# A change to a kernel

A Trainium2 kernel in raw Bass. Each change is traced through the code before it is run; then its result is given, and at the end why.

## The inputs

From the reference program:

~~~python
D_MODEL = 1024
BATCH = 1
SEQ = 2048
DEPTH = 1
MEM_LEN = 256
GLA_HEADS = 4
GLA_DK = D_MODEL // 16
GLA_DV = D_MODEL // 8
GLA_KW = GLA_HEADS * GLA_DK
GLA_WIDTH = GLA_HEADS * GLA_DV
GLA_GATE_RANK = 16
GLA_TAU = 16.0
GLA_CHUNK = 64
CONV_CH = D_MODEL // 4
CONV_WIDTH = 3
XA_HEADS = 4
XA_DH = D_MODEL // 16
XA_WIDTH = XA_HEADS * XA_DH
MIX_WIDTH = GLA_WIDTH + CONV_CH + XA_WIDTH
IN_SIZES = (GLA_KW, GLA_KW, GLA_WIDTH, GLA_WIDTH, GLA_GATE_RANK,
            CONV_CH, CONV_CH, CONV_CH, XA_WIDTH)
IN_COLS = sum(IN_SIZES)
D_FF = 4 * D_MODEL
LN_EPS = 1e-5
RMS_EPS = 1e-6
kernel_name = "hybrid_gla_shortconv_memxattn_deepnorm"
_drawn_inputs = setup_inputs
def setup_inputs(seed: int = 0) -> dict:
    key = jax.random.key(seed)
    ks = jax.random.split(key, 20)
    f32 = jnp.float32
    beta = (8.0 * DEPTH) ** -0.25
    def nrm(k, shape, scale):
        return jax.random.normal(k, shape, f32) * scale
    L = DEPTH
    return {
        "x": jax.random.normal(ks[0], (BATCH, SEQ, D_MODEL), f32),
        "mem": jax.random.normal(ks[1], (BATCH, MEM_LEN, D_MODEL), f32),
        "w_in": nrm(ks[2], (L, D_MODEL, IN_COLS), D_MODEL ** -0.5),
        "w_gate_up": nrm(ks[3], (L, GLA_GATE_RANK, GLA_KW), GLA_GATE_RANK ** -0.5),
        "b_gate": nrm(ks[4], (L, GLA_KW), 0.1),
        "conv_w": nrm(ks[5], (L, CONV_WIDTH, CONV_CH), CONV_WIDTH ** -0.5),
        "gla_norm_g": 1.0 + nrm(ks[6], (L, GLA_DV), 0.02),
        "w_mem_kv": nrm(ks[7], (L, D_MODEL, 2 * XA_WIDTH), D_MODEL ** -0.5),
        "w_out": nrm(ks[8], (L, MIX_WIDTH, D_MODEL), beta * MIX_WIDTH ** -0.5),
        "ln1_g": 1.0 + nrm(ks[9], (L, D_MODEL), 0.02),
        "ln1_b": nrm(ks[10], (L, D_MODEL), 0.02),
        "w_ff1": nrm(ks[11], (L, D_MODEL, D_FF), D_MODEL ** -0.5),
        "w_ff2": nrm(ks[12], (L, D_FF, D_MODEL), beta * D_FF ** -0.5),
        "ln2_g": 1.0 + nrm(ks[13], (L, D_MODEL), 0.02),
        "ln2_b": nrm(ks[14], (L, D_MODEL), 0.02),
    }
def setup_inputs(seed=0):
    import zlib
    import numpy as np
    out = dict(_drawn_inputs(seed))
    spreads = {}
    factors = {'b_gate': 6.1,
     'gla_norm_g': 22.899,
     'ln1_g': 2.734,
     'ln1_b': 2.766,
     'ln2_g': 7.522,
     'ln2_b': 7.883,
     'mem': 3.957,
     'w_mem_kv': 3.886}
    for name, (base, spread) in spreads.items():
        noise = np.random.default_rng([zlib.crc32(name.encode()), seed]).standard_normal(out[name].shape)
        drawn = base * np.exp(spread * noise) if base else spread * noise
        out[name] = __import__('jax').numpy.asarray(drawn.astype(out[name].dtype))
    for name, factor in factors.items():
        out[name] = (out[name] * factor).astype(out[name].dtype)
    return out
~~~

## The kernel

This version passes the check below. Parts that the changes do not touch are left out, as marked.

~~~python
from contextlib import ExitStack
import concourse.bass as bass
from concourse import mybir
F32 = mybir.dt.float32
F32R = mybir.dt.float32r
U8 = mybir.dt.uint8
ALU = mybir.AluOpType
ACT = mybir.ActivationFunctionType
AX_X = mybir.AxisListType.X
P = 128
BLK = 512
CH = 128
NCH = BLK // CH
LEVELS = [1, 2, 4, 8, 16, 32, 64]
DK, DV, HEADS = 64, 128, 4
RANK = 16
LN_EPS, RMS_EPS = 1e-5, 1e-6
ALPHA = 2.0 ** 0.25
TAU = 16.0
# ... lines 20 to 37 stand in the diff
    def three(dst, a_hi, a_lo, b_hi, b_lo, first, last, onto=False):
        pe.matmul(dst, a_hi, b_lo, start=first, stop=False, skip_group_check=onto)
        pe.matmul(dst, a_lo, b_hi, start=False, stop=False, skip_group_check=onto)
        return pe.matmul(dst, a_hi, b_hi, start=False, stop=last, skip_group_check=onto)
    return three
def hybrid_layer(nc, x, mem, w_in, w_gate_up, b_gate, conv_w, gla_norm_g, w_mem_kv, w_out,
                 ln1_g, ln1_b, w_ff1, w_ff2, ln2_g, ln2_b, normed, out):
    S, D = x.shape[1], x.shape[2]
    KT = D // P
    NBLK = S // BLK
# ... lines 48 to 54 left out
    win_v = w_in[0].rearrange("(k p) n -> p k n", p=P)
    wout_v = w_out[0].rearrange("(k p) n -> p k n", p=P)
    wkv_v = w_mem_kv[0].rearrange("(k p) n -> p k n", p=P)
    w1_v = w_ff1[0].rearrange("(k p) n -> p k n", p=P)
    w2_rows = w_ff2[0]
    COL_Q, COL_V, COL_G = 0, 512, 1024
# ... lines 61 to 75 stand in the diff
            return ctx.enter_context(nc.sbuf_tensor(name, shape, dt))
        def sem(name):
            return ctx.enter_context(nc.semaphore(name))
# ... lines 79 to 81 left out
        ident = sb("ident", [P, P])
        eps_ln = sb("eps_ln", [P, 1])
        stats = sb("stats", [P, 4, 2, 6])
# ... lines 85 to 90 left out
        ff.stats = sb("f_stats", [P, NT, 2, 6])
# ... lines 92 to 94 left out
        ones = sb("ones", [P, P])
# ... lines 96 to 99 left out
        with ExitStack() as expand:
# ... lines 101 to 115 left out
            with ExitStack() as early:
                early.enter_context(nc.sbuf_tensor("x_hi_first", [P, 3, 7, 512], F32R))
                x_ops2 = early.enter_context(nc.sbuf_tensor("x_ops2", [P, 2048], F32))
                early.enter_context(nc.sbuf_tensor("x_hi_rest", [P, 1536], F32))
                early.enter_context(nc.sbuf_tensor("x_lo_first", [P, 3, 7, 512], F32R))
                early.enter_context(nc.sbuf_tensor("x_lo_part", [P, 1560], F32))
# ... lines 122 to 125 left out
        with ExitStack() as contract:
            def contract_sb(name, shape, dt=F32):
                return contract.enter_context(nc.sbuf_tensor(name, shape, dt))
# ... lines 129 to 138 left out
        y_hi = sb("y_hi", [P, KT, BLK], F32R)
        y_lo = sb("y_lo", [P, KT, BLK], F32R)
        xT_hi = sb("xT_hi", [P, KT, BLK], F32R)
        xT_lo = sb("xT_lo", [P, KT, BLK], F32R)
# ... lines 143 to 148 stand in the diff
        k_dec = sb("k_dec", [P, BLK])
        b_last = sb("b_last", [P, 2, NCH])
        decay_last = sb("decay_last", [P, 2, NCH])
# ... lines 152 to 154 left out
        q_dec = sb("q_dec", [P, BLK])
        state = sb("state", [P, 2, 2, DV])
        oT = sb("oT", [P, 2, BLK])
        rr = sb("rr", [P, 2, BLK])
        with ExitStack() as at_gin:
            xq_low = at_gin.enter_context(nc.sbuf_tensor("xq_low", [P, 2, BLK], F32R))
        gin = sb("gin", [P, 2, BLK])
        with ExitStack() as at_y_raw:
            lowT = at_y_raw.enter_context(nc.sbuf_tensor("lowT", [6 * RANK, BLK], F32R))[:, :]
        y_raw = sb("y_raw", [P, 2, BLK])
        xy_raw = sb("xy_raw", [P, 2, BLK])
# ... lines 166 to 168 left out
        probs = xpT[:, 0, 0:2 * CH]
        mkT = sb("mkT", [P, 2, M], F32R)
        mv = sb("mv", [P, 2, 256])
        mem_rows = [v_rows[:, 2 * m:2 * m + 2, :].rearrange("p a n -> p (a n)") for m in range(2)]
        kv_raw = [raw[:, 0, :], raw[:, 1, :], y_raw.rearrange("p a n -> p (a n)"), xy_raw.rearrange("p a n -> p (a n)")]
# ... lines 174 to 179 stand in the diff
        rms_g = few[:, 26:27]
        eps_rms = few[:, 27:28]
        w_gate_raw = gin[0:6 * RANK, 0, P:P + 256]
        low_raw = gin[:, 0, 0:KT * RANK].rearrange("p (k n) -> p k n", k=KT)
        mask_f = gin[:, 1, 0:384].rearrange("p (l n) -> p l n", l=6)
        main_banks = ctx.enter_context(nc.psum_tensor("main", [P, RING, 512], F32))
        main = [main_banks[:, i, :] for i in range(RING)]
        sc_banks = ctx.enter_context(nc.psum_tensor("sc", [P, 2, 512], F32))
        sc = [sc_banks[:, i, :] for i in range(2)]
        ob = ctx.enter_context(nc.psum_tensor("ob", [P, 512], F32))
        aux = ctx.enter_context(nc.psum_tensor("aux", [P, 512], F32))
        raw_landed = [sem(f"raw_landed{i}") for i in range(RAW)]
        hi_done, lo_done, row_used = sem("hi_done"), sem("lo_done"), sem("row_used")
        main_done = sem("main_done")
        main_free = [sem(f"main_free{i}") for i in range(RING)]
        sc_done = [sem(f"sc_done{i}") for i in range(2)]
        sc_free = [sem(f"sc_free{i}") for i in range(2)]
        ob_done, ob_free = sem("ob_done"), sem("ob_free")
        aux_done, aux_free = sem("aux_done"), sem("aux_free")
# ... lines 199 to 205 left out
        small_landed, const_done, const_step = sem("small_landed"), sem("const_done"), sem("const_step")
        xt_hi_done = sem("xt_hi_done")
        low_hi_done, low_split, gate_hi = sem("low_hi_done"), sem("low_split"), sem("gate_hi")
# ... lines 209 to 215 stand in the diff
        act_step, dve_step = sem("act_step"), sem("dve_step")
        ff.banks, ff.main_banks, ff.sc_banks = [sc[0], sc[1], ob, aux], main_banks, sc_banks
        ff.main, ff.xg_banks = main, [[sc[0], sc[1]], [ob, aux]]
# ... lines 219 to 225 left out
        ff.sem, ff.raw, ff.w_hi, ff.w_lo, ff.ident, ff.eps_ln = sem, raw, w_hi, w_lo, ident, eps_ln
        ff.hi_done, ff.lo_done, ff.row_used = hi_done, lo_done, row_used
        ff.main_free, ff.main_done, ff.stored = main_free, main_done, stored
        ff.first_slot = 28 * NBLK + 4
        ff.h_dram = nc.dram_tensor("h_dram", (2, 7, 16, P, 512), F32, kind="Internal").ap()
        ff.t_dram = nc.dram_tensor("t_dram", (4, 16, P, 512), F32, kind="Internal").ap()
# ... lines 232 to 243 left out
        def turn(t, j):
            if isinstance(t, int) and t == 0 and j < 8:
                return j // 4
            return 7 * t - 1 + j // 4
# ... lines 248 to 260 left out
            def mark(self, ins):
                ins.then_inc(self.semaphore, 1)
                self.count += 1
            def settle(self):
                self.eng.wait_ge(self.semaphore, self.base + self.count)
# ... lines 266 to 387 left out
        def _(pe):
# ... lines 389 to 396 left out
            def column_quarter(t, j, q):
                if q == 0:
                    pe.wait_ge(lo_done, slot_n(t, j) + 1)
                    pe.wait_ge(main_free[j % 4], turn(t, j))
                hi = w_hi[:, j % RING, :].rearrange("p (k n) -> p k n", k=KT)
                lo = w_lo[:, j % RING, :].rearrange("p (k n) -> p k n", k=KT)
                for k in (2 * q, 2 * q + 1):
                    ins = three(main[j % 4][:, :], hi[:, k, :], lo[:, k, :], xT_hi[:, k, :], xT_lo[:, k, :],
                                k == 0, k == KT - 1)
                if q == 3:
                    ins.then_inc(main_done, 1)
# ... lines 408 to 410 left out
            def row_piece(t, j0, i, c, a_hi, a_lo, kt0):
                j = j0 + i
                if c == 0:
                    pe.wait_ge(lo_done, slot_n(t, j) + 1)
                if i == 0:
                    pe.wait_ge(main_free[c], turn(t, j0))
                hi = w_hi[:, j % RING, :].rearrange("p (k n) -> p k n", k=2)
                lo = w_lo[:, j % RING, :].rearrange("p (k n) -> p k n", k=2)
                tok = slice(P * c, P * c + P)
                for k in range(2):
                    ins = three(main[c][:, :], a_hi[:, kt0 + k, tok], a_lo[:, kt0 + k, tok], hi[:, k, :],
                                lo[:, k, :], i == 0 and k == 0, i == 3 and k == 1)
                if i == 3:
                    ins.then_inc(main_done, 1)
                elif c == 3:
                    ins.then_inc(row_used, 1)
            def output_piece(t, j0, i, c):
# ... lines 428 to 438 stand in the diff
            def score(t, hp, c):
                tok = slice(CH * c, CH * c + CH)
                if c == 0:
# ... lines 442 to 457 left out
                for part in range(2):
                    keys = slice(64 * part, 64 * part + 64)
                    for e in range(2):
                        head = slice(64 * e, 64 * e + 64)
# ... lines 462 to 464 left out
                            ins.then_inc(sc_done[e], 1)
            def attend(t, hp, c):
                tok = slice(CH * c, CH * c + CH)
# ... lines 468 to 490 stand in the diff
                        pe.wait_ge(main_free[i], turn(t, J_XQ) + 1)
                for e in range(2):
# ... lines 493 to 519 left out
            def mixer_block(t, with_out):
# ... lines 521 to 523 left out
                if with_out:
                    for piece in range(16):
# ... lines 526 to 531 stand in the diff
                for k in range(KT):
                    pe.matmul(aux[0:6 * RANK, :], low[:, k, :], xT_lo[:, k, :], start=k == 0, stop=False)
                    ins = pe.matmul(aux[0:6 * RANK, :], low[:, k, :], xT_hi[:, k, :], start=False, stop=k == KT - 1)
                ins.then_inc(aux_done, 1)
                for i in range(2):
                    column_tile(t, J_XQ + i)
                    aux_turn(t, AUX_GATE + i)
                    pe.matmul(aux[:, :], w_gate[:, P * i:P * i + P], lowT, start=True, stop=True
                              ).then_inc(aux_done, 1)
# ... lines 541 to 568 left out
                attend(t, 0, 0)
                done = 0
# ... lines 571 to 597 stand in the diff
                for b, bank in enumerate(banks):
                    for k in range(4):
                        src = mem_rows[m][:, P * (4 * b + k):P * (4 * b + k) + P]
# ... lines 601 to 643 left out
            pe.wait_ge(const_done, 2)
# ... lines 645 to 648 left out
            for piece in range(32):
                half, i, c = piece // 16, piece // 4 % 4, piece % 4
# ... lines 651 to 662 stand in the diff
            if isinstance(t, int) and t == 0 and j < 16:
                if 4 <= j < 8:
                    eng.wait_ge(main_done, j - 3 if j < 6 else 4)
                elif j >= 12:
# ... lines 667 to 679 stand in the diff
                if slot_n(t, j) in (2, 3):
                    act.wait_ge(kv_landed[j - 2], 16)
                    act.activation(w_hi[:, j, :], kv_raw[j], ACT.Copy).then_inc(hi_done, 1)
# ... lines 683 to 685 left out
                act.activation(w_hi[:, j % RING, :], raw[:, j % RAW, :], ACT.Copy).then_inc(hi_done, 1)
            def next_split(t, j):
                split(*following(t, j))
            def tile_done(t, j):
                act.wait_ge(main_done, slot_n(t, j) + 1)
            def xT_part(n, uses, b, j):
# ... lines 692 to 722 stand in the diff
                steps.settle()
                act.activation(rr[:, h, :], rr[:, h, :], ACT.Ln, bias=ones[:, 0:1]).then_inc(soft_ready, 1)
            def exponentials_q(t, hp):
                act.wait_ge(expo_ready, 4 * t + 2 * hp + 1)
                act.activation(q_lev[:, :, :], q_lev[:, :, :], ACT.Exp, scale=1.0 / TAU).then_inc(exp_ready, 1)
            def exponentials_k(t, hp):
                act.wait_ge(expo_ready, 4 * t + 2 * hp + 2)
# ... lines 730 to 734 left out
                if hp == 1:
                    act.wait_ge(ob_done, OB_USES * t + OB_GLA + 4)
# ... lines 737 to 768 stand in the diff
                act.activation(buf, buf, ACT.Exp, scale=-1.0).then_inc(gin_ready, 1)
# ... lines 770 to 777 stand in the diff
            def normalise(t, c, steps):
                act.wait_ge(ln_stats, 4 * (t - 1) + c + 1)
# ... lines 780 to 785 left out
                act.activation(rows[:, c, :], rows[:, c, :], ACT.Identity, scale=rstd[:, c:c + 1],
                               bias=nmean[:, c:c + 1]).then_inc(ln_out, 1)
            def mixer_block(t, with_out, steps):
# ... lines 789 to 853 left out
                for i in range(1, 4):
                    copy_tile(t, J_V + i, v_rows[:, i, :])
# ... lines 856 to 893 stand in the diff
            def mem_part(m, b):
                bank = (sc[b], (ob, aux)[b])[m]
# ... lines 896 to 899 left out
                act.activation(y_hi[:, 4 * b:4 * b + 4, P * m:P * m + P], bank.rearrange("p (k n) -> p k n", k=4),
                               ACT.Copy).then_inc(xt_hi_done, 1)
# ... lines 902 to 976 left out
        def _(dve):
# ... lines 978 to 982 left out
            def next_split(t, j):
                split(*following(t, j))
            def tile_done(t, j):
                dve.wait_ge(main_done, slot_n(t, j) + 1)
# ... lines 987 to 1022 left out
            def decayed(t, hp):
                for j in (J_Q + hp, J_K + hp):
                    dve.wait_ge(main_free[j % 4], turn(t, j) + 1)
                dve.wait_ge(exp_ready, 4 * t + 2 * hp + 1)
                for l, s in enumerate(LEVELS):
                    dst = q_lev[:, l, :].rearrange("p (n w) -> p n w", w=s)
                    dve.tensor_tensor(dst, dst, level_view(qT[:, hp, :], s)[:, :, s:2 * s], ALU.mult)
                dve.wait_ge(exp_ready, 4 * t + 2 * hp + 2)
                dve.tensor_tensor(gate[:, hp, :], qT[:, hp, :], kT[:, hp, :], ALU.mult)
                for l, s in enumerate(LEVELS[1:], 1):
                    dve.tensor_tensor(k_side(l), k_side(l), level_view(kT[:, hp, :], s)[:, :, 0:s], ALU.mult)
                dve.tensor_tensor(q_dec[:, :], q_dec[:, :], qT[:, hp, :], ALU.mult)
                dve.tensor_tensor(k_dec[:, :], k_dec[:, :], kT[:, hp, :], ALU.mult).then_inc(prep_ready, 1)
            def mask_scores(t, hp, c, steps):
                use = SC_USES * t + SC_FIRST + SC_GLA + 4 * hp + c + 1
                if isinstance(t, int) and t == 0 and hp == 0 and c == 0:
                    dve.wait_ge(const_done, 3)
                for e in range(2):
                    dve.wait_ge(sc_done[e], use)
                    steps.mark(dve.tensor_scalar(probs[:, CH * e:CH * e + CH], ident[:, :], sc[e][:, 448:449],
                                                 None, ALU.mult))
                steps.settle()
                steps.mark(dve.tensor_copy(level_view(probs[0:64, :], 64)[:, :, 64:128], sc_banks[0:64, :, 384:448]))
                for l, s in enumerate(LEVELS[:6]):
                    steps.settle()
                    dve.nop(nofuse=True)
                    dst = probs.rearrange("p (e n w) -> p e n w", e=2, w=2 * s)[:, :, :, s:2 * s]
                    mask = masks[:, l, :].rearrange("p (e n w) -> p e n w", e=2, w=s)
                    src = sc_banks[:, :, 64 * l:64 * l + 64].rearrange("p e (n w) -> p e n w", w=s)
                    if l < 5:
                        steps.mark(dve.copy_predicated(dst, mask, src))
                        continue
# ... lines 1055 to 1103 stand in the diff
                    steps.mark(dve.scalar_tensor_tensor(out=acc, in0=u[:, ch, w:w + BLK], scalar=taps[:, ch, w:w + 1],
                                                        in1=acc, op0=ALU.mult, op1=ALU.add))
# ... lines 1106 to 1112 stand in the diff
                if half == 0:
                    dve.wait_ge(res_landed[c], 16 * t)
                dst = rows[:, c, 512 * half:512 * half + 512]
                dve.scalar_tensor_tensor(out=dst, in0=dst, scalar=ALPHA, in1=main[c][:, :],
                                         op0=ALU.mult, op1=ALU.add).then_inc(main_free[c], 1)
            def statistics(t, j0, c, steps):
                dve.wait_ge(main_free[c], turn(t, j0) + 1)
# ... lines 1120 to 1125 left out
                dve.tensor_scalar(nmean[:, c:c + 1], mvar[:, c, 0:1], -1.0, None, ALU.mult).then_inc(ln_stats, 1)
            def query_low(t, i):
                dve.wait_ge(xq_hi_ready, 2 * t + i + 1)
                if t == 0:
# ... lines 1130 to 1136 stand in the diff
            def softmax_max(t, j, steps):
                for e in range(2):
                    dve.wait_ge(sc_done[e], SC_USES * t + SC_FIRST + SC_XA + 2 * j + 1)
# ... lines 1140 to 1142 left out
                dve.tensor_scalar(xnmax[:, :], xmax[:, :], -1.0, None, ALU.mult).then_inc(xmax_ready, 1)
# ... lines 1144 to 1151 left out
            def mixer_block(t, with_out, steps):
# ... lines 1153 to 1216 left out
                next_split(t, J_V + 2)
                update_state(t, 0, 0)
                mask_scores(t, 0, 1, steps)
# ... lines 1220 to 1266 stand in the diff
            dve.memset(state[:, :, :, :], 0.0)
            dve.memset(u[:, :, :], 0.0)
            def mem_part(m, b):
                dve.wait_ge(xt_hi_done, 2 * m + b + 1)
                dst = (slice(None), slice(4 * b, 4 * b + 4), slice(P * m, P * m + P))
                bank = (sc[b], (ob, aux)[b])[m]
                dve.tensor_tensor(y_lo[dst], bank.rearrange("p (k n) -> p k n", k=4), y_hi[dst].bitcast(F32),
                                  ALU.subtract).then_inc((sc_free[b], mem_free)[m], 1)
# ... lines 1275 to 1391 left out
    dst = ff.x_piece_of[at][:, :].rearrange("p (k a j n) -> p k a j n", k=2, a=2, j=2)
# ... lines 1393 to 1401 left out
        t0, c0 = 1024 + 512 * k + 256 * quarter, 512 * j + P * kt
# ... lines 1403 to 1416 left out
        act.activation(half, half, ACT.Identity, scale=ff.g1_col[:, 4 * j + kt:4 * j + kt + 1],
                       bias=ff.b1_col[:, 4 * j + kt:4 * j + kt + 1]).then_inc(ff.x_evac, 1)
def x_transposes(pe, ff, q):
    at = piece_set(q)
    banks = ff.xg_banks[q % 2]
    use = PIECE_USE[q]
    src = ff.x_piece_of[at][:, :].rearrange("p (t j n) -> p t j n", t=4, j=2)
# ... lines 1424 to 1432 left out
    at, kt = piece_set(q), q // 2 % 4
# ... lines 1434 to 1453 left out
    kt, tok = q // 2, slice(256 * (q % 2), 256 * (q % 2) + 256)
# ... lines 1455 to 1485 left out
    elif o in (0, 5, 6):
# ... lines 1487 to 1530 left out
    sem, acc = ff.sem, ff.acc
    w_hi, w_lo, eps_ln = ff.w_hi, ff.w_lo, ff.eps_ln
    g1_row, b1_row, g2_row, b2_row = ff.g1_row, ff.b1_row, ff.g2_row, ff.b2_row
    stats, mvar, rstd, nmean = ff.stats, ff.mvar, ff.rstd, ff.nmean
# ... lines 1535 to 1563 left out
        at, o = (slice(2 * (r % 2), 2 * (r % 2) + 2), X_OF[r // 2])
# ... lines 1565 to 2100 left out
~~~

## The check

Each version is built for the chip and then run in the instruction-level simulator with its race detector on. The run must end, and the outputs must be finite and agree with the reference within bounds. A version can fail by a data race, a semaphore race, a deadlock, NaN or inf, wrong values, a read of memory that it has not written, or a refusal by the build. The simulator fills memory that was never written with NaN and refuses most reads of bytes that still belong to an earlier tile. The race detector takes semaphore waits and drains, with what follows from them, as order. Queue order serves between TensorE's matmuls and transposes, except in the row-tile case below; on another engine it does not order a compute instruction's write after an earlier compute instruction's read, whatever the distance. It also counts as data races, when nothing orders them, two engines on one PSUM bank and 32-partition quadrant, reads included; two matmuls from different row tiles of one tiling mode into one bank and quadrant; and two Pool instructions in which different Q7 cores both read or both write the same 16 partitions, the cores being counted from each operand's start partition. A wait on an engine's compute instruction covers its earlier compute instructions. Most reads of SBUF or PSUM bytes last written under another tensor's name are refused, padding included.

## Change 1, to the kernel above

~~~diff
--- before.py
+++ after.py
@@ -20,18 +20,20 @@
 RAW = 2
 RING = 4
 J_OUT_A, J_XQ, J_Q, J_OUT_B, J_K, J_C0, J_H0, J_V = 0, 4, 6, 8, 12, 14, 15, 16
-J_B0, J_G0, J_G1, J_C1, J_H1, J_B1, J_G2, J_G3 = range(20, 28)
-GATE_TILE = [J_G0, J_G1, J_G2, J_G3]
+J_G, J_B0, J_C1, J_H1, J_B1 = 20, 24, 25, 26, 27
 SC_FIRST, SC_XT, SC_XA, SC_GLA, SC_USES = 1, 0, 4, 12, 20
 OB_XA, OB_GLA, OB_USES = 0, 4, 12
-AUX_LOW, AUX_GATE, AUX_GLA, AUX_PAIR, AUX_USES = 0, 1, 3, 7, 17
-ACT_STEPS_FIRST, ACT_STEPS = 12, 24
+AUX_LOW, AUX_GATE, AUX_K, AUX_USES = 0, 1, (3, 8), 17
+AUX_STATE, AUX_Y = ((4, 5, 6, 7), (9, 10, 12, 14)), ((11, 13), (15, 16))
+FREE_K, FREE_STATE, FREE_Y, FREE_USES = (3, 8), ((4, 5, 6, 7), (9, 10, 11, 12)), ((11, 12), (13, 13)), 13
+ACT_STEPS_FIRST, ACT_STEPS = 15, 27
 DVE_STEPS_FIRST, DVE_STEPS = 96, 108
 K_ORDER = [3, 0, 2, 1]
-K_READY = [2, 5, 6, 8]
-ROWS_USED_B = 34
+K_READY = [2, 4, 6, 8]
+ROWS_USED_B = 46
 X_BEFORE = (0, 6, 9, 13)
-Y_TILE = [6, 7, 4, 0, 1, 5, 2, 3]
+Y_TILE = [6, 7, 0, 1, 4, 5, 2, 3]
+Y_BEHIND = (0, 2)
 class Shared:
     pass
 def three_products(pe):
@@ -61,15 +63,15 @@
     COL_LOW = 1536
     COL_B, COL_C, COL_H, COL_XQ = 1552, 1808, 2064, 2320
     SLOT_COL = {J_Q: 0, J_Q + 1: 128, J_K: 256, J_K + 1: 384, J_XQ: COL_XQ, J_XQ + 1: COL_XQ + 128,
-                J_C0: COL_C, J_H0: COL_H, J_B0: COL_B, J_C1: COL_C + 128, J_H1: COL_H + 128, J_B1: COL_B + 128,
-                J_G0: COL_G, J_G1: COL_G + 128, J_G2: COL_G + 256, J_G3: COL_G + 384}
+                J_C0: COL_C, J_H0: COL_H, J_B0: COL_B, J_C1: COL_C + 128, J_H1: COL_H + 128, J_B1: COL_B + 128}
     def slot_source(j):
         for half, j0 in ((0, J_OUT_A), (1, J_OUT_B)):
             if j0 <= j < j0 + 4:
                 k = 2 * K_ORDER[j - j0]
                 return wout_v[:, k:k + 2, 512 * half:512 * half + 512]
-        if J_V <= j < J_V + 4:
-            return win_v[:, 2 * (j - J_V):2 * (j - J_V) + 2, COL_V:COL_V + 512]
+        for col, j0 in ((COL_V, J_V), (COL_G, J_G)):
+            if j0 <= j < j0 + 4:
+                return win_v[:, 2 * (j - j0):2 * (j - j0) + 2, col:col + 512]
         return win_v[:, :, SLOT_COL[j]:SLOT_COL[j] + P]
     with ExitStack() as ctx:
         def sb(name, shape, dt=F32):
@@ -143,6 +145,8 @@
         qT = sb("qT", [P, 2, BLK])
         kT = sb("kT", [P, 2, BLK])
         v_rows = sb("v_rows", [P, NCH, HEADS * DV])
+        with ExitStack() as at_xqT:
+            sig = at_xqT.enter_context(nc.sbuf_tensor("sig", [P, 2, BLK], F32))
         xqT = sb("xqT", [P, 2, BLK], F32R)
         u = sb("u", [P, 2, BLK + 2])
         gate = sb("gate", [P, 2, BLK])
@@ -174,6 +178,11 @@
         masks = sb("masks", [P, 6, 2 * 64], U8)
         low = sb("low", [P, KT, 6 * RANK], F32R)
         w_gate = sb("w_gate", [6 * RANK, 256], F32R)
+        squares = sb("squares", [P, 2 * DV])
+        stats_row = stats.rearrange("p c i n -> p (c i n)")
+        o_sums, o_scale = stats_row[:, 0:16], stats_row[:, 16:32]
+        o_rows = [tile.rearrange("p a (b n) -> p (a b) n", n=2 * DV) for tile in (oT, xy_raw)]
+        out_gate = [rr[:, 0, :], rr[:, 1, :], gin[:, 1, :], y_raw[:, 1, :]]
         xmax, xnmax, xsum, xrec = (few[:, 4 * i:4 * i + 4] for i in range(4))
         taps = few[:, 16:22].rearrange("p (c w) -> p c w", c=2)
         gate_bias = few[:, 22:24]
@@ -209,7 +218,7 @@
         ln_stats, ln_rstd, ln_out = sem("ln_stats"), sem("ln_rstd"), sem("ln_out")
         soft_ready = sem("soft_ready")
         expo_ready, exp_ready, prep_ready = sem("expo_ready"), sem("exp_ready"), sem("prep_ready")
-        sq_ready, rms_ready, on_ready = sem("sq_ready"), sem("rms_ready"), sem("on_ready")
+        rms_ready, silu_ready, yrow_ready = sem("rms_ready"), sem("silu_ready"), sem("yrow_ready")
         gin_ready, yraw_ready, yhi_ready, y_ready = sem("gin_ready"), sem("yraw_ready"), sem("yhi_ready"), sem("y_ready")
         xmax_ready, xp_ready = sem("xmax_ready"), sem("xp_ready")
         xq_hi_ready, mk_hi_ready = sem("xq_hi_ready"), sem("mk_hi_ready")
@@ -428,11 +437,11 @@
                 if j0 == J_OUT_A and c == 0:
                     pe.wait_ge(y_ready, 8 * (t - 1) + K_READY[i])
                 row_piece(t, j0, i, c, y_hi, y_lo, 2 * K_ORDER[i])
-            def aux_turn(t, use):
-                pe.wait_ge(aux_free, AUX_USES * t + use)
+            def aux_turn(t, freed):
+                pe.wait_ge(aux_free, FREE_USES * t + freed)
             def transpose_k(t, hp):
                 pe.wait_ge(prep_ready, 2 * t + hp + 1)
-                aux_turn(t, AUX_GLA + AUX_PAIR * hp)
+                aux_turn(t, FREE_K[hp])
                 for c in range(NCH):
                     ins = pe.transpose(aux[:, P * c:P * c + P], k_dec[:, CH * c:CH * c + CH], ident[:, :])
                 ins.then_inc(aux_done, 1)
@@ -468,23 +477,29 @@
                 for e in range(2):
                     pe.wait_ge(sc_free[e], SC_USES * t + SC_FIRST + SC_GLA + 4 * hp + c + 1)
                 pe.wait_ge(ob_free, OB_USES * t + OB_GLA + 4 * hp + c)
-                aux_turn(t, AUX_GLA + AUX_PAIR * hp + 1 + c)
+                aux_turn(t, FREE_STATE[hp][c])
+                if hp == 1 and c >= 2:
+                    pe.wait_ge(y_ready, 8 * t + c + 1)
                 if hp == 0:
                     pe.wait_ge(main_free[c], turn(t, J_V) + 1)
                 for e in range(2):
                     vh = v_rows[:, c, DV * (2 * hp + e):DV * (2 * hp + e) + DV]
-                    pe.matmul(ob[:, DV * e:DV * e + CH], vh, probs[:, CH * e:CH * e + CH], start=True, stop=False)
-                    ins = pe.matmul(ob[:, DV * e:DV * e + CH], state[:, hp, e, :], q_dec[:, tok],
+                    pe.matmul(ob[:, DV * e:DV * e + DV], probs[:, CH * e:CH * e + CH], vh, start=True, stop=False)
+                    ins = pe.matmul(ob[:, DV * e:DV * e + DV], q_dec[:, tok], state[:, hp, e, :],
                                     start=False, stop=True)
                 ins.then_inc(ob_done, 1)
                 for e in range(2):
                     ins = pe.matmul(aux[64 * e:64 * e + 64, 0:DV], k_dec_rows[:, c, 64 * e:64 * e + 64],
                                     v_rows[:, c, DV * (2 * hp + e):DV * (2 * hp + e) + DV], start=True, stop=True)
                 ins.then_inc(aux_done, 1)
-            def mean_square(t, hp, e):
-                aux_turn(t, AUX_GLA + AUX_PAIR * hp + 5 + e)
-                pe.wait_ge(sq_ready, 4 * t + 2 * hp + e + 1)
-                pe.matmul(aux[:, :], ones[:, :], rr[:, e, :], start=True, stop=True).then_inc(aux_done, 1)
+            def y_transposes(t, hp, e):
+                aux_turn(t, FREE_Y[hp][e])
+                if hp == 1 and e == 1:
+                    pe.wait_ge(y_ready, 8 * t + 7)
+                pe.wait_ge(yrow_ready, 8 * t + 4 * hp + 4)
+                for c in range(NCH):
+                    ins = pe.transpose(aux[:, P * c:P * c + P], o_rows[hp][:, c, DV * e:DV * e + DV], ident[:, :])
+                ins.then_inc(aux_done, 1)
             def xattn_score(t, j):
                 if j == 0:
                     for i in range(2):
@@ -526,6 +541,9 @@
                         if piece in X_BEFORE:
                             x_transposes(X_BEFORE.index(piece))
                         output_piece(t, J_OUT_A, piece // 4, piece % 4)
+                        if piece in Y_BEHIND:
+                            y_transposes(t - 1, 1, Y_BEHIND.index(piece))
+                    pe.wait_ge(y_ready, 8 * t)
                 pe.wait_ge(sc_free[0], SC_USES * t + SC_FIRST + 4)
                 pe.wait_ge(sc_free[1], SC_USES * t + SC_FIRST + 4)
                 aux_turn(t, AUX_LOW)
@@ -571,27 +589,25 @@
                 def quarters(n):
                     nonlocal done
                     for i in range(done, done + n):
-                        column_quarter(t, J_B0 + i // 4, i % 4)
+                        if i < 16:
+                            row_piece(t, J_G, i // 4, i % 4, xT_hi, xT_lo, 2 * (i // 4))
+                        else:
+                            column_quarter(t, J_G + i // 4, i % 4)
                     done += n
                 for c in range(1, NCH):
                     score(t, 0, c)
                     quarters(3)
                     attend(t, 0, c)
-                quarters(3)
-                mean_square(t, 0, 0)
-                quarters(5)
-                mean_square(t, 0, 1)
-                quarters(1)
+                quarters(9)
                 for c in range(NCH):
                     score(t, 1, c)
                     if c == 0:
                         transpose_k(t, 1)
                     quarters(3)
                     attend(t, 1, c)
-                quarters(1)
-                mean_square(t, 1, 0)
-                quarters(1)
-                mean_square(t, 1, 1)
+                    if c in (1, 2):
+                        y_transposes(t, 0, c - 1)
+                quarters(2)
                 assert done == 32
             def mem_transposes(m, banks):
                 pe.wait_ge(mem_landed[m], 16)
@@ -651,12 +667,15 @@
                 if half == 0 and c == 0:
                     pe.wait_ge(y_ready, 8 * (NBLK - 1) + K_READY[i])
                 row_piece(NBLK, 4 * half, i, c, y_hi, y_lo, 2 * K_ORDER[i])
+                if piece in Y_BEHIND:
+                    y_transposes(NBLK - 1, 1, Y_BEHIND.index(piece))
                 if piece == X_PIECES[0]:
                     pe.wait_ge(sc_free[0], SC_USES * NBLK + SC_FIRST)
                     pe.wait_ge(sc_free[1], SC_USES * NBLK + SC_FIRST)
                 elif piece == X_PIECES[1]:
                     pe.wait_ge(ob_free, OB_USES * NBLK)
-                    pe.wait_ge(aux_free, AUX_USES * NBLK)
+                    pe.wait_ge(aux_free, FREE_USES * NBLK)
+                    pe.wait_ge(y_ready, 8 * NBLK)
                 if piece in X_PIECES:
                     x_transposes(pe, ff, X_PIECES.index(piece))
         def reuse(eng, t, j):
@@ -667,13 +686,13 @@
                     eng.wait_ge(main_done, slot_n(0, j - 8) + 1)
                 return
             p = j - 4
-            group = {0: 0, 8: 1, 16: 2}.get(p - p % 4)
+            group = {0: 0, 8: 1, 16: 2, 20: 3}.get(p - p % 4)
             if isinstance(t, int) and t == NBLK and p >= 4:
                 group = 1
             if p < 0 or group is None or p % 4 == 3:
                 eng.wait_ge(main_done, slot_n(t, p) + 1)
             else:
-                eng.wait_ge(row_used, 9 * t - 6 + 3 * group + p % 4 + 1)
+                eng.wait_ge(row_used, 12 * t - 6 + 3 * group + p % 4 + 1)
         @block.scalar
         def _(act):
             def split(t, j):
@@ -692,31 +711,26 @@
                 act.wait_ge(sc_done[b], uses + 1)
                 act.activation(xT_hi[:, 4 * b:4 * b + 4, P * j:P * j + P],
                                sc[b][:, :].rearrange("p (k n) -> p k n", k=4), ACT.Copy).then_inc(xt_hi_done, 1)
-            def gate_in(t, i):
-                if i < 2 and isinstance(t, int) and t == 0:
-                    act.wait_ge(const_done, 3)
-                    return
-                if i in (2, 5):
-                    j = J_H0 if i == 2 else J_H1
-                    act.wait_ge(main_free[j % 4], turn(t, j) + 1)
-                else:
-                    act.wait_ge(yraw_ready, 6 * t + {0: -1, 1: 0, 3: 2, 4: 3}[i])
             def y_part(t, i):
                 if i < 2:
-                    if not (isinstance(t, int) and t == 0):
+                    if t > 0:
                         tile_done(t, J_OUT_B + 3)
-                    src = xy_raw[:, i, :]
                     act.wait_ge(ob_free, OB_USES * t + OB_XA + 4)
+                    act.activation(y_hi[:, Y_TILE[i], :], xy_raw[:, i, :], ACT.Copy).then_inc(yhi_ready, 1)
+                elif i in (4, 5):
+                    act.wait_ge(yraw_ready, 2 * t + i - 3)
+                    act.activation(y_hi[:, Y_TILE[i], :], y_raw[:, 0, :], ACT.Copy).then_inc(yhi_ready, 1)
                 else:
-                    act.wait_ge(yraw_ready, 6 * t + i - 2 + 1)
-                    src = y_raw[:, i % 2, :]
-                act.activation(y_hi[:, Y_TILE[i], :], src, ACT.Copy).then_inc(yhi_ready, 1)
+                    hp, head = (0, i - 2) if i < 4 else (1, i - 6)
+                    act.wait_ge(aux_done, AUX_USES * t + AUX_Y[hp][head] + 1)
+                    act.activation(y_hi[:, Y_TILE[i], :], aux[:, :], ACT.Copy, scale=rms_g[:, 0:1]
+                                   ).then_inc(yhi_ready, 1)
             def gate_copy(t, h, steps):
                 act.wait_ge(aux_done, AUX_USES * t + AUX_GATE + h + 1)
                 act.activation(gate[:, h, :], aux[:, :], ACT.Identity, bias=gate_bias[:, h:h + 1]
                                ).then_inc(aux_free, 1)
                 act.wait_ge(aux_free, AUX_USES * t + AUX_GATE + h + 1)
-                act.wait_ge(on_ready, 4 * t)
+                act.wait_ge(yrow_ready, 8 * t)
                 steps.mark(act.activation(rr[:, h, :], gate[:, h, :], ACT.Abs))
                 steps.settle()
                 steps.mark(act.activation(rr[:, h, :], rr[:, h, :], ACT.Exp, scale=-1.0))
@@ -737,32 +751,36 @@
                 act.activation(q_dec[:, :], gate[:, hp, :], ACT.Exp, scale=1.0 / TAU)
                 act.activation(decay_last[:, hp, :], b_last[:, hp, :], ACT.Exp, scale=1.0 / TAU).then_inc(exp_ready, 1)
             def copy_k_dec(t, hp):
-                act.wait_ge(aux_done, AUX_USES * t + AUX_GLA + AUX_PAIR * hp + 1)
+                act.wait_ge(aux_done, AUX_USES * t + AUX_K[hp] + 1)
                 act.activation(k_dec_rows[:, :, :], aux[:, :].rearrange("p (c n) -> p c n", c=NCH), ACT.Copy
                                ).then_inc(aux_free, 1)
             def copy_o(t, hp, c):
                 act.wait_ge(ob_done, OB_USES * t + OB_GLA + 4 * hp + c + 1)
+                if hp == 1 and c == 0:
+                    act.wait_ge(y_ready, 8 * t + 2)
+                act.activation(o_rows[hp][:, c, :], ob[:, 0:2 * DV], ACT.Copy)
+                act.wait_ge(ob_free, OB_USES * t + OB_GLA + 4 * hp + c)
+                for e in range(2):
+                    at = 8 * hp + 2 * c + e
+                    ins = act.activation(squares[:, DV * e:DV * e + DV], ob[:, DV * e:DV * e + DV], ACT.Square,
+                                         accum_out=o_sums[:, at:at + 1])
+                ins.then_inc(ob_free, 1)
+            def inverse_rms(t, hp, c0, c1, steps):
+                act.wait_ge(ob_free, OB_USES * t + OB_GLA + 4 * hp + c1)
+                at = slice(8 * hp + 2 * c0, 8 * hp + 2 * c1)
+                steps.mark(act.activation(o_sums[:, at], o_sums[:, at], ACT.Ln, scale=1.0 / DV, bias=eps_rms[:, :]))
+                steps.settle()
+                act.activation(o_scale[:, at], o_sums[:, at], ACT.Exp, scale=-0.5).then_inc(rms_ready, 1)
+            def copy_gate(t, c):
                 if c == 0:
-                    act.wait_ge(yraw_ready, 6 * t + 3 * hp)
-                act.activation(oT[:, :, CH * c:CH * c + CH], ob[:, 0:2 * CH].rearrange("p (e n) -> p e n", e=2),
-                               ACT.Copy).then_inc(ob_free, 1)
-            def square(t, hp):
-                act.wait_ge(on_ready, 4 * t + 2 * hp)
-                act.wait_ge(ob_free, OB_USES * t + OB_GLA + 4 * hp + 4)
-                for e in range(2):
-                    act.activation(rr[:, e, :], oT[:, e, :], ACT.Square).then_inc(sq_ready, 1)
-            def inverse_rms(t, hp, e):
-                use = AUX_USES * t + AUX_GLA + AUX_PAIR * hp + 5 + e
-                act.wait_ge(aux_done, use + 1)
-                act.activation(rr[:, e, :], aux[:, :], ACT.Ln, scale=1.0 / DV, bias=eps_rms[:, :]).then_inc(aux_free, 1)
-                act.wait_ge(aux_free, use + 1)
-                act.activation(rr[:, e, :], rr[:, e, :], ACT.Exp, scale=-0.5).then_inc(rms_ready, 1)
-            def sigmoid(t, g, steps):
-                tile_done(t, GATE_TILE[g])
-                use = (1, 2, 4, 5)[g]
-                gate_in(t, use)
-                buf = gin[:, use % 2, :]
-                steps.mark(act.activation(buf, main[GATE_TILE[g] % 4][:, :], ACT.Exp, scale=-1.0))
+                    act.wait_ge(expo_ready, 4 * t + 1)
+                copy_tile(t, J_G + c, out_gate[c])
+            def sigmoid(t, c, steps):
+                buf = sig[:, c % 2, :]
+                act.wait_ge(main_free[c], turn(t, J_G) + 1)
+                if c >= 2:
+                    act.wait_ge(silu_ready, 4 * t + c - 1)
+                steps.mark(act.activation(buf, out_gate[c], ACT.Exp, scale=-1.0))
                 steps.settle()
                 steps.mark(act.activation(buf, buf, ACT.Ln, bias=ones[:, 0:1]))
                 steps.settle()
@@ -770,8 +788,11 @@
             def conv_c(t, ch):
                 j = (J_C0, J_C1)[ch]
                 tile_done(t, j)
-                gate_in(t, 3 * ch)
-                act.activation(gin[:, ch, :], main[j % 4][:, :], ACT.Copy).then_inc(main_free[j % 4], 1)
+                if ch == 1:
+                    act.wait_ge(main_free[J_H0 % 4], turn(t, J_H0) + 1)
+                elif t == 0:
+                    act.wait_ge(const_done, 3)
+                act.activation(gin[:, 0, :], main[j % 4][:, :], ACT.Copy).then_inc(main_free[j % 4], 1)
             def copy_tile(t, j, dst, scale=1.0):
                 tile_done(t, j)
                 act.activation(dst, main[j % 4][:, :], ACT.Copy, scale=scale).then_inc(main_free[j % 4], 1)
@@ -856,38 +877,39 @@
                 next_split(t, J_V + 3)
                 copy_o(t, 0, 0)
                 copy_o(t, 0, 1)
-                next_split(t, J_B0)
+                next_split(t, J_G)
                 copy_o(t, 0, 2)
-                sigmoid(t, 0, steps)
                 exponentials_q(t, 1)
                 copy_o(t, 0, 3)
-                square(t, 0)
+                inverse_rms(t, 0, 0, 4, steps)
+                copy_gate(t, 0)
                 exponentials_k(t, 1)
-                next_split(t, J_G0)
-                inverse_rms(t, 0, 0)
+                copy_gate(t, 1)
+                next_split(t, J_G + 1)
+                copy_gate(t, 2)
+                copy_gate(t, 3)
+                sigmoid(t, 0, steps)
                 sigmoid(t, 1, steps)
-                next_split(t, J_G1)
+                next_split(t, J_G + 2)
+                copy_k_dec(t, 1)
+                sigmoid(t, 2, steps)
+                sigmoid(t, 3, steps)
+                copy_o(t, 1, 0)
+                next_split(t, J_G + 3)
+                conv_c(t, 1)
+                copy_o(t, 1, 1)
+                inverse_rms(t, 1, 0, 2, steps)
                 y_part(t, 2)
-                inverse_rms(t, 0, 1)
+                next_split(t, J_B0)
+                copy_o(t, 1, 2)
+                y_part(t, 3)
+                y_part(t, 4)
                 next_split(t, J_C1)
-                copy_k_dec(t, 1)
-                y_part(t, 3)
-                conv_c(t, 1)
-                y_part(t, 4)
-                copy_o(t, 1, 0)
+                copy_o(t, 1, 3)
+                inverse_rms(t, 1, 2, 4, steps)
                 next_split(t, J_H1)
-                copy_o(t, 1, 1)
+                y_part(t, 5)
                 next_split(t, J_B1)
-                copy_o(t, 1, 2)
-                sigmoid(t, 2, steps)
-                next_split(t, J_G2)
-                copy_o(t, 1, 3)
-                square(t, 1)
-                inverse_rms(t, 1, 0)
-                inverse_rms(t, 1, 1)
-                y_part(t, 5)
-                sigmoid(t, 3, steps)
-                next_split(t, J_G3)
                 y_part(t, 6)
                 y_part(t, 7)
             nc.scalar.preload_act_table_set("natural_log_exp_and_others")
@@ -1055,49 +1077,48 @@
                     for e in range(2):
                         dve.copy_predicated(dst[:, e], mask[:, e], src[:, e]).then_inc(sc_free[e], 1)
             def update_state(t, hp, c):
-                dve.wait_ge(aux_done, AUX_USES * t + AUX_GLA + AUX_PAIR * hp + 1 + c + 1)
+                dve.wait_ge(aux_done, AUX_USES * t + AUX_STATE[hp][c] + 1)
                 for e in range(2):
                     r = slice(64 * e, 64 * e + 64)
                     ins = dve.scalar_tensor_tensor(out=state[r, hp, e, :], in0=state[r, hp, e, :],
                                                    scalar=decay_last[r, hp, c:c + 1], in1=aux[r, 0:DV],
                                                    op0=ALU.mult, op1=ALU.add)
                 ins.then_inc(aux_free, 1)
-            def normalise_o(t, hp, e):
-                dve.wait_ge(rms_ready, 4 * t + 2 * hp + e + 1)
-                dve.scalar_tensor_tensor(out=oT[:, e, :], in0=oT[:, e, :], scalar=rms_g[:, 0:1], in1=rr[:, e, :],
-                                         op0=ALU.mult, op1=ALU.mult).then_inc(on_ready, 1)
             def y_low(t, i):
-                src = xy_raw[:, i, :] if i < 2 else y_raw[:, i % 2, :]
                 dve.wait_ge(yhi_ready, 8 * t + i + 1)
-                dve.tensor_tensor(y_lo[:, Y_TILE[i], :], src, y_hi[:, Y_TILE[i], :].bitcast(F32), ALU.subtract
-                                  ).then_inc(y_ready, 1)
-            def silu(t, g):
-                j, use = GATE_TILE[g], (1, 2, 4, 5)[g]
-                buf = gin[:, use % 2, :]
-                dve.wait_ge(gin_ready, 4 * t + g + 1)
-                dve.tensor_tensor(buf, buf, main[j % 4][:, :], ALU.mult).then_inc(main_free[j % 4], 1)
-            def y_place(t, i):
-                dve.wait_ge(y_ready, 8 * t + max(i - 1, 2))
-            def gated(t, g):
-                j, use, i = GATE_TILE[g], (1, 2, 4, 5)[g], (3, 4, 6, 7)[g]
-                dve.wait_ge(on_ready, 4 * t + g + 1)
-                dve.wait_ge(main_free[j % 4], turn(t, j) + 1)
-                y_place(t, i)
-                dve.tensor_tensor(y_raw[:, i % 2, :], oT[:, g % 2, :], gin[:, use % 2, :], ALU.mult
-                                  ).then_inc(yraw_ready, 1)
+                dst, high = y_lo[:, Y_TILE[i], :], y_hi[:, Y_TILE[i], :].bitcast(F32)
+                if i in (2, 3, 6, 7):
+                    dve.scalar_tensor_tensor(out=dst, in0=aux[:, :], scalar=rms_g[:, 0:1], in1=high,
+                                             op0=ALU.mult, op1=ALU.subtract).then_inc(y_ready, 1)
+                else:
+                    src = xy_raw[:, i, :] if i < 2 else y_raw[:, 0, :]
+                    dve.tensor_tensor(dst, src, high, ALU.subtract).then_inc(y_ready, 1)
+            def silu(t, c):
+                dve.wait_ge(gin_ready, 4 * t + c + 1)
+                dve.tensor_tensor(out_gate[c], out_gate[c], sig[:, c % 2, :], ALU.mult).then_inc(silu_ready, 1)
+            def gated(t, hp, c):
+                dve.wait_ge(rms_ready, 3 * t + (1 + (1 + c // 2 if hp else 0)))
+                dve.wait_ge(silu_ready, 4 * t + c + 1)
+                for e in range(2):
+                    at = 8 * hp + 2 * c + e
+                    rows_of = o_rows[hp][:, c, DV * e:DV * e + DV]
+                    ins = dve.scalar_tensor_tensor(out=rows_of, in0=rows_of, scalar=o_scale[:, at:at + 1],
+                                                   in1=out_gate[c][:, DV * (2 * hp + e):DV * (2 * hp + e) + DV],
+                                                   op0=ALU.mult, op1=ALU.mult)
+                ins.then_inc(yrow_ready, 1)
             def conv_input(t, ch, j, steps):
                 steps.mark(dve.tensor_copy(u[:, ch, 0:2], u[:, ch, BLK:BLK + 2]))
                 steps.settle()
                 tile_done(t, j)
                 c_tile = J_C0 if ch == 0 else J_C1
                 dve.wait_ge(main_free[c_tile % 4], turn(t, c_tile) + 1)
-                dve.tensor_tensor(u[:, ch, 2:BLK + 2], gin[:, ch, :], main[j % 4][:, :], ALU.mult
+                dve.tensor_tensor(u[:, ch, 2:BLK + 2], gin[:, 0, :], main[j % 4][:, :], ALU.mult
                                   ).then_inc(main_free[j % 4], 1)
             def conv(t, ch, j, steps):
-                acc = y_raw[:, ch, :]
+                acc = y_raw[:, 0, :]
                 h_tile = J_H0 if ch == 0 else J_H1
                 dve.wait_ge(main_free[h_tile % 4], turn(t, h_tile) + 1)
-                y_place(t, 2 + 3 * ch)
+                dve.wait_ge(y_ready, 8 * t + (5 if ch else 2))
                 steps.mark(dve.tensor_scalar(acc, u[:, ch, 0:BLK], taps[:, ch, 0:1], None, ALU.mult))
                 for w in (1, 2):
                     steps.settle()
@@ -1106,7 +1127,7 @@
                 steps.settle()
                 tile_done(t, j)
                 dve.tensor_tensor(acc, acc, main[j % 4][:, :], ALU.mult).then_inc(yraw_ready, 1)
-                dve.wait_ge(yraw_ready, 6 * t + 3 * ch + 1)
+                dve.wait_ge(yraw_ready, 2 * t + ch + 1)
                 dve.tensor_copy(xmax[:, 0:1], main[j % 4][:, 0:1]).then_inc(main_free[j % 4], 1)
             def output_tile(t, j0, half, c):
                 tile_done(t, j0 + c)
@@ -1130,7 +1151,7 @@
                     dve.wait_ge(const_done, 3)
                     dve.wait_ge(low_hi_done, 4)
                 else:
-                    dve.wait_ge(yraw_ready, 6 * t)
+                    dve.wait_ge(yrow_ready, 8 * t)
                 dve.scalar_tensor_tensor(out=xq_low[:, i, :], in0=main[i][:, :], scalar=DK ** -0.5,
                                          in1=xqT[:, i, :].bitcast(F32), op0=ALU.mult, op1=ALU.subtract
                                          ).then_inc(main_free[i], 1)
@@ -1220,47 +1241,45 @@
                 next_split(t, J_V + 3)
                 update_state(t, 0, 1)
                 mask_scores(t, 0, 2, steps)
-                conv(t, 0, J_B0, steps)
                 update_state(t, 0, 2)
                 mask_scores(t, 0, 3, steps)
                 exponents_q(t, 1)
                 exponents_k(t, 1)
+                update_state(t, 0, 3)
+                next_split(t, J_G)
+                decayed(t, 1)
+                next_split(t, J_G + 1)
                 silu(t, 0)
-                update_state(t, 0, 3)
+                silu(t, 1)
+                mask_scores(t, 1, 0, steps)
+                next_split(t, J_G + 2)
+                update_state(t, 1, 0)
+                silu(t, 2)
+                mask_scores(t, 1, 1, steps)
+                silu(t, 3)
+                for c in range(NCH):
+                    gated(t, 0, c)
+                next_split(t, J_G + 3)
+                update_state(t, 1, 1)
+                conv(t, 0, J_B0, steps)
+                mask_scores(t, 1, 2, steps)
+                y_low(t, 2)
                 next_split(t, J_B0)
-                decayed(t, 1)
-                next_split(t, J_G0)
-                next_split(t, J_G1)
-                normalise_o(t, 0, 0)
-                gated(t, 0)
-                mask_scores(t, 1, 0, steps)
-                normalise_o(t, 0, 1)
-                y_low(t, 2)
-                silu(t, 1)
-                gated(t, 1)
-                update_state(t, 1, 0)
-                mask_scores(t, 1, 1, steps)
+                update_state(t, 1, 2)
+                gated(t, 1, 0)
+                gated(t, 1, 1)
+                mask_scores(t, 1, 3, steps)
                 y_low(t, 3)
+                y_low(t, 4)
+                conv_input(t, 1, J_H1, steps)
                 next_split(t, J_C1)
-                conv_input(t, 1, J_H1, steps)
-                update_state(t, 1, 1)
-                mask_scores(t, 1, 2, steps)
-                y_low(t, 4)
+                update_state(t, 1, 3)
+                gated(t, 1, 2)
+                gated(t, 1, 3)
                 next_split(t, J_H1)
-                update_state(t, 1, 2)
-                mask_scores(t, 1, 3, steps)
                 conv(t, 1, J_B1, steps)
-                update_state(t, 1, 3)
+                y_low(t, 5)
                 next_split(t, J_B1)
-                silu(t, 2)
-                next_split(t, J_G2)
-                normalise_o(t, 1, 0)
-                normalise_o(t, 1, 1)
-                gated(t, 2)
-                y_low(t, 5)
-                silu(t, 3)
-                gated(t, 3)
-                next_split(t, J_G3)
                 y_low(t, 6)
                 y_low(t, 7)
             dve.memset(k_lev[:, :, :], 0.0)
~~~

### Trace

1. Hunks in order.
 - Constants: tiles renumbered, with J_G = 20..23 as row tiles. `AUX_USES` stays 17 and `FREE_USES` = 13 is new. Step totals, `ROWS_USED_B`, `Y_TILE` and `K_READY` change.
 - Weight slots: G slots become row slots.
 - Buffers: `sig` under `xqT`, `squares`, `o_sums`/`o_scale` in `stats`, `o_rows` over `oT` and `xy_raw`, and `out_gate` over `rr`, `gin`, `y_raw`.
 - Semaphores: `silu_ready` and `yrow_ready` replace `sq_ready` and `on_ready`.
 - PE: `aux_turn` in units of 13, `attend` with swapped operands, `y_transposes`, G row pieces, tail waits.
 - `reuse`: group 3.
 - ACT: `y_part`, `gate_copy` (one wait altered), `copy_o`, `inverse_rms`, `copy_gate`, `sigmoid`, `conv_c`, and a new order.
 - DVE: `update_state`, `y_low`, `silu`, `gated`, `conv`, `query_low`, and a new order.

2. Row weights. `row_piece` increments `row_used` for i = 0..2 at c == 3. That gives 6 in block 0 (V, G) and 12 in later blocks. `12 * t - 6 + 3 * group + p % 4 + 1` gives 1 for t=0 slot 16, 4 for t=0 slot 20, and 7 for t=1 slot 0. At the end, 12*4-6 = 42, and 46 is 4 above it, as 34 was above 30. Closed.

3. PE pieces. `quarters` runs 9, 9, 12 and 2, which is 32. The first 16 are G row pieces and the other 16 cover tiles 24..27 in quarters. Bank c for G is opened once, at i == 0, k == 0. Tile 24 waits `turn(t,24)` = 7t+5, which `copy_gate(0)` supplies. Closed.

4. `attend` operands. `probs` as stationary operand with `vh` moving gives tokens by DV, and `q_dec[:, tok]` with `state` gives the same shape. Both fill 128 columns at `DV * e`, start then stop, in `ob`. `gated` picks G columns `DV * (2 * hp + e)`, matching the head. After the transpose, the partition is the value column, so `rms_g[:, 0:1]` as a per-partition scale fits. Closed.

5. Y order. `Y_TILE` puts 6,7 first, then 0,1, then 4,5, then 2,3. `K_ORDER` [3,0,2,1] with `K_READY` [2,4,6,8] asks for exactly those pairs. Closed.

6. Step and rms counts. ACT loses no marks and gains three from `inverse_rms`: 12+3 = 15 and 24+3 = 27. `rms_ready` rises 3 per block, and `gated` waits 3t+1, 3t+2 and 3t+3. Closed.

7. Does a new alias lose an ordering?
 - `sig` over `xqT`: the next block's query copy comes after `y_part(t,6)`. That waits for PE's transpose, which waited `yrow_ready` 8t+8, later than every `silu`.
 - `rr` as out_gate: the next write is behind `act.wait_ge(yrow_ready, 8 * t)`.
 - `xy_raw` as o_rows[1]: `copy_o(t,1,0)` waits `y_ready` 8t+2, after `y_low(1)`.
 - `gin[:, 0]`: `conv_c(1)` waits H0's `main_free`.
 - `y_raw[:, 0]`: the second conv waits `y_ready` 8t+5, after `y_low(4)`.
 - `o_scale` is read by `gated`, and later DVE work is behind `yhi_ready` for part 6. The closing chain runs through `yrow_ready`.

8. `aux_done` per block, in PE order: low 0, gate 1–2, K 3, states 4–7, K 8, states 9 and 10, y 11, state 12, y 13, state 14. Then y 15 and 16 follow in the next block's pieces 0 and 2. The total is 17, which matches `AUX_STATE` and `AUX_Y`.

9. `aux_free` per block. The printed increments are gate copy 2, `copy_k_dec` 2 and `update_state` 8. The low use supplies 1, because the first gate matmul waits for 1. The four mean-square releases went with the old `inverse_rms`. Neither `y_part` nor `y_low` increments `aux_free`; they use `yhi_ready` and `y_ready`. The total is 13, which `FREE_USES` states and `aux_turn` uses: 13t, 13t+1, 13t+2, 13t+3, up to 13t+13.

10. Does every waiter on `aux_free` use 13? The tail does: `FREE_USES * NBLK`. `gate_copy` does not. After its first activation, `.then_inc(aux_free, 1)`, it still has `act.wait_ge(aux_free, AUX_USES * t + AUX_GATE + h + 1)`, with `AUX_USES` = 17.
 - t=0, h=0: waits 2. The count is 1 (low) + 1 = 2 and it passes.
 - t=0, h=1: waits 3, and the count is 3.
 - t=1, h=0: waits 17+1+0+1 = 19. The count is 13 + 1 (low) + 1 (this copy) = 15.

11. Can the missing four arrive from another engine? The other printed releases in block 1 are gate h=1, `copy_k_dec`, and DVE's `update_state`. The first two are later instructions on the ACT queue, behind this wait. `update_state(1,0,0)` needs `aux_done` 17+4+1 = 22. PE reaches that only after `transpose_k(1,0)` and the attend with `aux_turn` 13+4 = 17. PE can issue gate matmul h=1 at 15, but the next use wants 16, which only ACT's second copy supplies. The K transpose also needs `prep_ready`, which follows `exp_ready` from ACT. Everything is behind the stopped queue, so the count stays at 15.

12. Could the old block's releases be undercounted? The old total was 1 + 2 + 2*(1+4+2) = 17, equal to the old `AUX_USES`. Taking out four mean-square uses leaves 13, and PE's own `aux_turn(1, 0)` waits exactly 13. Some writers of low sit in lines left out. For the wait to pass, they would have to supply four more, and the gate count at t=0 would then no longer follow the scheme. The finding stands: 19 is asked and 15 is reached.

13. Remaining places, briefly. PE's y transposes of hp 0 need `aux_free` 11 and 12, which `update_state(1,1)` and `(1,2)` supply before the matching waits. `attend(1,2)` and `attend(1,3)` wait `y_ready` 8t+3 and 8t+4, and DVE reaches `y_low(2)` after mask 2 and `y_low(3)` after mask 3. No cycle is found there. `squares` adds 1 KiB per partition and the total cannot be formed. For `ACT.Copy` with a [P,1] scale, the Trainium skill's ScalarE page says an ACTIVATE takes scale as an immediate or a per-partition pointer. The skill's page on ScalarE activation tables gives Copy its own operand handling without naming a ban.

14. Weighing. SEQ 2048 over 512 gives four blocks, so block 1 runs on every schedule. The first block goes through `gate_copy` cleanly. The second is forecast to stop ACT at `aux_free` >= 19 with the semaphore at 15, and the other engines run dry behind it. A refusal by the build, over space or the Copy scale, is possible but has no supporting line. The forecast is a hang.

Verdict before the run: it deadlocks (chance of passing: 3 in 100).

### Result

The version deadlocked.

~~~text
DeadlockException: Deadlock detected!
simulate(): machine quiescent with 12 timeline(s) still parked — deadlock:
  Core 0: DVE waits for ACT, ACT waits for DVE.
  Core 0: DVE is stuck at I-8207 (TensorTensor, kernel.py:1003): hi_done (Sem102) is 32 and must be >= 33. ACT I-6464 (Activation, kernel.py:705) would add 1, but comes 5 instructions after I-6456, where ACT is stuck; 419 more instructions would add to it.
  Core 0: ACT is stuck at I-6456 (EventSemaphore, just before kernel.py:734): aux_free (Sem117) is 15 and must be >= 19. DVE I-8433 (TensorScalarPtr, kernel.py:1083) would add 1, but comes 147 instructions after I-8207, where DVE is stuck; 36 more instructions would add to it.
  Core 0: PE is stuck at I-2056 (EventSemaphore, just before kernel.py:512): main_free1 (Sem107) is 7 and must be >= 8. ACT I-6569 (Activation, kernel.py:798) would add 1, but comes 73 instructions after I
~~~

## Trying a fix

Step 10 found this: the message's `aux_free` at 15 against 19 is `gate_copy`'s second wait, for t=1 and h=0. DVE's `hi_done` 32 against 33 and PE's `main_free1` 7 against 8 both name later ACT instructions. The text is cut within PE's line.

~~~diff
--- before.py
+++ after.py
@@ -730,5 +730,5 @@
                 act.activation(gate[:, h, :], aux[:, :], ACT.Identity, bias=gate_bias[:, h:h + 1]
                                ).then_inc(aux_free, 1)
-                act.wait_ge(aux_free, AUX_USES * t + AUX_GATE + h + 1)
+                act.wait_ge(aux_free, FREE_USES * t + AUX_GATE + h + 1)
                 act.wait_ge(yrow_ready, 8 * t)
                 steps.mark(act.activation(rr[:, h, :], gate[:, h, :], ACT.Abs))
~~~

With 13 per block the wait asks 15 and 16 in block 1, exactly the counts that each gate copy's own increment brings, so ACT goes on. The other printed waits on `aux_free` already use `FREE_USES`, and those on `aux_done` rightly keep 17. No space is added. What remains is a second fault beyond block 1, in the new aliases over `xqT`, `gin` and `stats` or in the closing pieces, which the stop kept from running. Chance of passing: 75 in 100.

The patched version passed the check.

The patched version passed, so block 1 and the closing pieces run with the wait at 13 per block; it was not run on a chip. The patch cures the fault: the wait still holds `Abs` until the copy into `gate` is complete. It gives up nothing of the change, and no other printed wait on `aux_free` needs mending. The forecast's "What remains is a second fault" named only a risk; the check found none.

## Why change 1 failed

The deciding rule, from the code, is that a wait needs a count that can be reached without whatever stands behind that wait. Before the change each of a block's 17 uses of `aux` counted once in `aux_done` and once in `aux_free`, so one constant served both. Block 0 hides the difference, because t = 0 drops the factor. A chip would hang too: the Trainium skill's page on debugging hangs lists unsatisfiable semaphore waits as a cause (not run).

The trace in hindsight. The forecast of a deadlock was right. Step 10 decided it by evaluating the wait left in `gate_copy` at t=1, h=0, and step 11 showed that the missing releases are behind ACT's queue or need its output.

Steps 9 and 12 took the low use's single release partly on inference, since its line is left out; the reported count of 15 supports it. The first run also settles the build doubts of steps 13 and 14, because the simulator ran into block 1. That stop did not test the alias orderings of step 7 and the `y_ready` waits of step 13 to the end; the patched version keeps them and passed.

To carry over. When a change gives a bank's done and free semaphores different counts per block, evaluate every wait on each semaphore at t=1, including waits in unchanged lines where an engine waits for its own increment.
